# A change to a kernel

A Trainium2 kernel in Tile for eight cores. Each change is traced through the code before it is run; then its result is given, and at the end why.

## The inputs

From the reference program:

~~~python
D_MODEL = 1024
BATCH = 1
SEQ = 1024
DEPTH = 1
DEC_BATCH = 1
DEC_SEQ = 256
PAST_LEN = 128
F32 = jnp.float32
HEAD_DIM = 64
MIX_WIDTH = D_MODEL
N_HEADS_A = MIX_WIDTH // (2 * HEAD_DIM)
WIDTH_A = N_HEADS_A * HEAD_DIM
N_HEADS_B = MIX_WIDTH // (2 * HEAD_DIM)
N_KV_B = N_HEADS_B // 4
WIDTH_B = N_HEADS_B * HEAD_DIM
KV_WIDTH_B = N_KV_B * HEAD_DIM
IN_COLS = 3 * WIDTH_A + WIDTH_B + 2 * KV_WIDTH_B
SPLITS = (WIDTH_A, 2 * WIDTH_A, 3 * WIDTH_A, 3 * WIDTH_A + WIDTH_B, 3 * WIDTH_A + WIDTH_B + KV_WIDTH_B)
DILATED_PATTERNS = ((128, 1), (512, 4), (2048, 16))
ROPE_THETA = 500000.0
ROPE_DIMS_A = HEAD_DIM // 4
AXIAL_THETA = 10000.0
GRID_W = 64
Q_BLOCK = 128
N_GROUPS = 4
EXPERTS_PER_GROUP = 8
N_EXPERTS = N_GROUPS * EXPERTS_PER_GROUP
TOP_K_IN_GROUP = 2
D_EXPERT = D_MODEL // 2
MOE_BLOCK = 128
EPS = 1e-6
NEG = -1e30
kernel_name = 'hybrid_dilated_axial_hmoe_encoder'
_drawn_inputs = setup_float32
def setup_float32(seed: int = 0) -> dict:
    key = jax.random.key(0)
    ks = jax.random.split(key, 26)
    D = D_MODEL
    nrm = jax.random.normal
    return {
        'x_prompt': nrm(ks[0], (BATCH, SEQ, D), F32),
        'x_sample': nrm(ks[1], (DEC_BATCH, DEC_SEQ, D), F32),
        'c_prompt': nrm(ks[2], (BATCH, D), F32),
        'c_sample': nrm(ks[3], (DEC_BATCH, D), F32),
        'ln1_g': 1.0 + 0.05 * nrm(ks[4], (DEPTH, D), F32),
        'ln2_g': 1.0 + 0.05 * nrm(ks[5], (DEPTH, D), F32),
        'w_ada': 0.5 * D ** -0.5 * nrm(ks[6], (DEPTH, D, 6 * D), F32),
        'b_ada': 0.02 * nrm(ks[7], (DEPTH, 6 * D), F32),
        'w_in': D ** -0.5 * nrm(ks[8], (DEPTH, D, IN_COLS), F32),
        'w_out': MIX_WIDTH ** -0.5 * nrm(ks[9], (DEPTH, MIX_WIDTH, D), F32),
        'qn_g': 1.0 + 0.05 * nrm(ks[10], (DEPTH, HEAD_DIM), F32),
        'kn_g': 1.0 + 0.05 * nrm(ks[11], (DEPTH, HEAD_DIM), F32),
        'on_a_g': 1.0 + 0.05 * nrm(ks[12], (DEPTH, WIDTH_A), F32),
        'on_b_g': 1.0 + 0.05 * nrm(ks[13], (DEPTH, WIDTH_B), F32),
        'w_rg': D ** -0.5 * nrm(ks[14], (DEPTH, D, N_GROUPS), F32),
        'b_rg': 0.01 * nrm(ks[15], (DEPTH, N_GROUPS), F32),
        'w_re': D ** -0.5 * nrm(ks[16], (DEPTH, D, N_EXPERTS), F32),
        'b_re': 0.01 * nrm(ks[17], (DEPTH, N_EXPERTS), F32),
        'w1': D ** -0.5 * nrm(ks[18], (DEPTH, N_EXPERTS, D, D_EXPERT), F32),
        'w3': D ** -0.5 * nrm(ks[19], (DEPTH, N_EXPERTS, D, D_EXPERT), F32),
        'w2': D_EXPERT ** -0.5 * nrm(ks[20], (DEPTH, N_EXPERTS, D_EXPERT, D), F32),
        'lnf_g': 1.0 + 0.05 * nrm(ks[21], (D,), F32),
        'w_adaf': 0.5 * D ** -0.5 * nrm(ks[22], (D, 2 * D), F32),
        'b_adaf': 0.02 * nrm(ks[23], (2 * D,), F32),
    }
def setup_float32(seed=0):
    import zlib
    import numpy as np
    out = dict(_drawn_inputs(seed))
    spreads = {}
    factors = {'ln1_g': 4.974,
     'ln2_g': 3.299,
     'qn_g': 8.0,
     'kn_g': 8.0,
     'on_a_g': 4.43,
     'on_b_g': 4.625,
     'b_rg': 37.895,
     'b_re': 8.0}
    for name, (base, spread) in spreads.items():
        noise = np.random.default_rng([zlib.crc32(name.encode()), seed]).standard_normal(out[name].shape)
        drawn = base * np.exp(spread * noise) if base else spread * noise
        out[name] = jnp.asarray(drawn.astype(out[name].dtype))
    for name, factor in factors.items():
        out[name] = (out[name] * factor).astype(out[name].dtype)
    return out
def setup_inputs():
    return {k: jnp.asarray(v).astype(jnp.bfloat16) for k, v in setup_float32(0).items()}
~~~

## The kernel

This version passes the check below. Parts that the changes do not touch are left out, as marked.

~~~python
import numpy as np
import concourse.bass as bass
from concourse import mybir
from concourse.kernels.custom_comms.mesh import (
    tile_mesh_allgather_device as mesh_ag,
    tile_mesh_alltoall_device as mesh_a2a,
)
from concourse.replica_groups import get_dma_mask_from_physical, logical_to_physical_core_id
from concourse.libnrt import PhysicalAddress
F32 = mybir.dt.float32
BF16 = mybir.dt.bfloat16
F16 = mybir.dt.float16
# ... lines 13 to 18 left out
RG = [list(range(8))]
AXES = ("core_a", "core_b", "hbm")
EPS = 1e-6
def input_shard_spec():
    e = (None, AXES, None, None)
    return {"w1": e, "w3": e, "w2": e}
def _tables():
# ... lines 26 to 34 left out
    cc, sc = tab(tok % 64, 32, f(10000.0))
    cb = np.concatenate([cr, cr, cc, cc], -1)
# ... lines 37 to 57 left out
def kernel(tc, ins, outs):
# ... lines 59 to 63 left out
    V, S, G, T = nc.vector, nc.scalar, nc.gpsimd, nc.tensor
    def rsqrt(out, in0, scale, eps):
        V.tensor_scalar(out=out, in0=in0, scalar1=scale, scalar2=eps, op0=ALU.mult, op1=ALU.add)
        S.activation(out=out, in_=out, func=ACT.Sqrt)
        V.reciprocal(out=out, in_=out)
    def newton(y, v, t, eng):
        V.tensor_scalar(out=y.bitcast(I32), in0=v.bitcast(I32), scalar1=1, scalar2=None, op0=ALU.logical_shift_right)
        V.tensor_scalar(out=y.bitcast(I32), in0=y.bitcast(I32), scalar1=-1.0, scalar2=1597463007.0, op0=ALU.mult, op1=ALU.add)
        for _ in range(3):
            if eng is V:
                V.scalar_tensor_tensor(out=t, in0=y, scalar=-0.5, in1=y, op0=ALU.mult, op1=ALU.mult)
                V.tensor_tensor(out=t, in0=t, in1=v, op=ALU.mult)
                V.scalar_tensor_tensor(out=y, in0=t, scalar=1.5, in1=y, op0=ALU.add, op1=ALU.mult)
            else:
                eng.tensor_tensor(out=t, in0=y, in1=y, op=ALU.mult)
                eng.tensor_tensor(out=t, in0=t, in1=v, op=ALU.mult)
                eng.tensor_scalar(out=t, in0=t, scalar1=-0.5, scalar2=1.5, op0=ALU.mult, op1=ALU.add)
                eng.tensor_tensor(out=y, in0=y, in1=t, op=ALU.mult)
    h2all = nc.dram_tensor("h2all", [1280, 1024], F16)
    pbuf = nc.dram_tensor("pbuf", [1408, 1024], BF16)
    from contextlib import ExitStack
    with ExitStack() as top:
        pp = top.enter_context(tc.tile_pool(name="pp", bufs=1))
# ... lines 87 to 92 stand in the diff
            return ps.tile(shape, dt, tag="o", name="ps_o")
        qk_cm = tc.tile_pool(name="qk", bufs=1)
        qk = qk_cm.__enter__()
        p1_cm = tc.tile_pool(name="p1", bufs=1)
        p1 = p1_cm.__enter__()
        misc = pp.tile([128, 129], F32, name="misc")
        nc.scalar.dma_start(out=misc[:], in_=misc_d[:, 0:129])
        ct = pp.tile([128, 2, 8], BF16, name="ct")
        nc.sync.dma_start(out=ct[:, 0, :], in_=ins["c_prompt"][0].rearrange("(p k) -> p k", k=8))
# ... lines 102 to 110 left out
        pid = nc.sync.partition_id()
# ... lines 112 to 114 left out
        def load_mod(q):
            src = w_ada if q < 6 else w_adaf
            base = (q if q < 6 else q - 6) * 1024
            nc.sync.dma_start(out=wa[:, :, q, :], in_=src[:, :, ds(pid * 128 + base, 128)])
        vrow = pp.tile([24, 128], BF16, name="vrow")
        V.memset(vrow[:], 0.0)
        r128 = lambda a: a.rearrange("(r j) -> r j", j=128)
        nc.sync.dma_start(out=vrow[0:6, :], in_=ins["b_ada"][0].rearrange("(q n) -> q n", n=1024)[:, ds(pid * 128, 128)])
        nc.sync.dma_start(out=vrow[6:8, :], in_=ins["b_adaf"].rearrange("(q n) -> q n", n=1024)[:, ds(pid * 128, 128)])
# ... lines 124 to 129 left out
        kv = pid // 4
        def load_W():
            for i, off in enumerate((pid * 64, pid * 64 + 512, pid * 64 + 1536, kv * 64 + 2048, pid * 64 + 1024, kv * 64 + 2176)):
# ... lines 133 to 138 left out
        identF = misc[:, 0:128]
# ... lines 140 to 145 left out
        gown = pp.tile([64, 2], BF16, name="gown")
        for h, name in enumerate(("on_a_g", "on_b_g")):
            nc.sync.dma_start(out=gown[:, h : h + 1], in_=ins[name][0][ds(pid * 64, 64)].rearrange("(j o) -> j o", o=1))
        gsc = pp.tile([65, 2], F32, name="gsc")
        G.memset(gsc[:], 1.0)
        G.tensor_copy(out=gsc[0:64, :], in_=gown[:])
        rope = p1.tile([128, rope_np.shape[1]], F32, name="rope")
        nc.sync.dma_start(out=rope[:], in_=rope_d[:, :])
        gq = p1.tile([128, 2, 64], BF16, name="gq")
        nc.sync.dma_start(out=gq[:, 0, :], in_=ins["qn_g"][0:1, :].to_broadcast([128, 64]))
        nc.sync.dma_start(out=gq[:, 1, :], in_=ins["kn_g"][0:1, :].to_broadcast([128, 64]))
# ... lines 157 to 160 left out
        Wr = pp.tile([128, 8, 36], BF16, name="Wr")
        nc.sync.dma_start(out=Wr[:, :, 0:4], in_=ins["w_rg"][0].rearrange("(k p) n -> p k n", p=128))
        nc.sync.dma_start(out=Wr[:, :, 4:36], in_=ins["w_re"][0].rearrange("(k p) n -> p k n", p=128))
        brow = pp.tile([1, 36], BF16, name="brow")
# ... lines 165 to 167 left out
        tc.keep_in_program_order(G.memset(zero[:], 0.0))
        for i in range(11):
            nc.sync.dma_start(out=pbuf[i * 128 : (i + 1) * 128, :], in_=zero[:])
        identB = pp.tile([128, 128], BF16, name="identB")
        V.tensor_copy(out=identB[:], in_=identF)
        identH = pp.tile([128, 128], F16, name="identH")
        V.tensor_copy(out=identH[:], in_=identF)
        triH = pp.tile([128, 128], F16, name="triH")
        G.tensor_copy(out=triH[:], in_=triF)
        iotaH = pp.tile([128, 128], F16, name="iotaH")
        G.tensor_copy(out=iotaH[:], in_=iotaF)
        onesH = pp.tile([128, 128], F16, name="onesH")
# ... lines 180 to 183 left out
        V.tensor_copy(out=selH[:], in_=selF)
        tselH = pp.tile([12, 4, 80], F16, name="tselH")
        G.tensor_copy(out=tselH[:].rearrange("p q t -> p (q t)"), in_=tselF)
        tg = pp.tile([128, 10, 4, 3], F16, name="tg")
        G.tensor_copy(out=tg[:, :, :, 0], in_=tokidF.unsqueeze(2).to_broadcast([128, 10, 4]))
        cf = pp.tile([128, 16], F32, name="cf")
        ctv = ct[:].rearrange("p s k -> p (s k)")
        S.activation(out=cf[:], in_=ctv, func=ACT.Exp, scale=-1.0)
        V.tensor_scalar_add(cf[:], cf[:], 1.0)
        V.reciprocal(out=cf[:], in_=cf[:])
# ... lines 194 to 196 left out
        V.tensor_copy(out=cs4[:, :, 0:2], in_=cfv)
# ... lines 198 to 201 left out
        V.tensor_copy(out=vec[:], in_=pv[:])
        modc = pp.tile([128, 8, 8, 2], F32, name="modc")
        def do_mod(q0, q1):
# ... lines 205 to 212 left out
            pr = ps_o([2 * n, 128])
# ... lines 214 to 225 left out
        SH1, SC1, G1, SH2, SC2, G2, SHF, SCF = range(8)
# ... lines 227 to 257 left out
        V.tensor_copy(out=gqf[:, 0, :], in_=gq[:, 0, :])
# ... lines 259 to 262 left out
        V.tensor_copy(out=sv[:, :, 0, :], in_=gv[:, :, 1, :])
        V.tensor_copy(out=sv[:, :, 1, :], in_=gv[:, :, 0, :])
# ... lines 265 to 287 left out
        def rope_calc(t0):
# ... lines 289 to 321 left out
            pr = proj[:, t0:t1, 0:256].rearrange("p t (h g d) -> p t h g d", h=2, g=2)
            stg = qk.tile([128, n, 2, 3, 2, 64], F16, tag="stg", bufs=2, name="stg")
            for h in range(2):
# ... lines 325 to 330 left out
                G.tensor_copy(out=stg[:, :, h, 1, 1, :], in_=stg[:, :, h, 1, 0, :])
            vv = proj[:, t0:t1, 256:384]
            S.copy(out=vh[:, t0:t1, :], in_=vv)
            G.tensor_tensor(out=vl[:, t0:t1, :], in0=vv, in1=vh[:, t0:t1, :], op=ALU.subtract)
            return stg
        def rope_T(t0, stg):
            t1 = t0 + 2
            for h in range(2):
# ... lines 339 to 342 left out
                (S.copy if h else V.tensor_copy)(out=qs[h][:, :, t0 * 128 : t1 * 128], in_=pt[:].rearrange("p a t q -> p a (t q)"))
        order = tc.manual_schedule(engines={mybir.EngineType.PE})
# ... lines 345 to 354 left out
        shh = pp.tile([128, 8, 2], F16, name="shh")
        shl = pp.tile([128, 8, 2], F16, name="shl")
        V.tensor_copy(out=shh[:], in_=modc[:, :, SH1, :])
        V.tensor_sub(shl[:], modc[:, :, SH1, :], shh[:])
        pb = ps_o([2, 384])
# ... lines 360 to 364 left out
        brh = pp.tile([2, 384], F16, name="brh")
        brl = pp.tile([2, 384], F16, name="brl")
        V.tensor_copy(out=brh[:], in_=pb[:])
# ... lines 368 to 371 left out
        for s in range(2):
            pbb = ps_o([128, 384])
            T.matmul(pbb[:], lhsT=selH[:, s * 128 : (s + 1) * 128], rhs=brh[:], start=True, stop=False)
            T.matmul(pbb[:], lhsT=selH[:, s * 128 : (s + 1) * 128], rhs=brl[:], start=False, stop=True)
            S.copy(out=biasb[:, s, :], in_=pbb[:])
# ... lines 377 to 394 left out
        xown = pp.tile([128, 8, 160], BF16, name="xown")
        nc.sync.dma_start(out=xown[:, :, 0:128], in_=xT[:, :, ds(pid * 128, 128)])
        nc.sync.dma_start(out=xown[:, :, 128:160], in_=xT[:, :, ds(pid * 32 + 1024, 32)])
# ... lines 398 to 406 left out
        qkv_out(8, pq)
        rope_T(4, st4)
        mallH = qk.tile([12, 1024], F16, name="mallH")
        S.copy(out=mallH[:], in_=mall[:].rearrange("a r c -> a (r c)"))
        use_mod(2, 8, mall)
        a2 = gain(SC2, 16, "a2")
        st6 = rope_calc(6)
        st8 = rope_calc(8)
# ... lines 415 to 426 stand in the diff
                    nc.sync.dma_start(out=t[:, e, c : c + kk // 4], in_=src[:, c : c + kk // 4])
            return t
        late = top.enter_context(tc.tile_pool(name="late", bufs=1, side="right", reuse_waits="tile"))
        wl_cm = tc.tile_pool(name="wl", bufs=1, side="right", reuse_waits="tile")
        wl = wl_cm.__enter__()
        wo_cm = tc.tile_pool(name="wo", bufs=1, side="right", reuse_waits="tile")
        wo = wo_cm.__enter__()
        at_cm = tc.tile_pool(name="at", bufs=1, reuse_waits="tile")
        at = at_cm.__enter__()
        Wst = []
        for h in range(2):
            t = wo.tile([128, 8, 1024], BF16, name=f"Wout{h}")
            src = ins["w_out"][0][h * 512 : (h + 1) * 512, :].rearrange("(r j) n -> j r n", j=64)
            for r in range(0, 8, 2):
                for d in range(2):
                    nc.sync.dma_start(out=t[d * 64 : d * 64 + 64, r : r + 2], in_=src[:, r : r + 2])
            Wst.append(t)
# ... lines 444 to 459 stand in the diff
                for m in range(8):
                    T.matmul(pc2[:], lhsT=sh2[:, hl, m, :], rhs=Wr[:, m, :], start=False, stop=(hl == 1 and m == 7))
            crow = pp.tile([2, 2, 36], F16, name="crow")
            V.tensor_copy(out=crow[:, 0], in_=pc2[:])
            V.tensor_tensor(out=crow[:, 1], in0=pc2[:], in1=crow[:, 0], op=ALU.subtract)
            pcb = ps_o([128, 2, 36])
            for s in range(2):
                for hl in range(2):
# ... lines 468 to 474 stand in the diff
        def make_row(q, eng):
            pt = ps_s()
            for c in range(2):
                T.matmul(pt[0:80, c * 512 : (c + 1) * 512], lhsT=tselH[:, q, :], rhs=mallR[:, c * 512 : (c + 1) * 512], start=True, stop=True)
            if q == 2:
                V.scalar_tensor_tensor(out=rowb[:, q, :], in0=pt[0:80, :], scalar=1.0, in1=lnfb[:], op0=ALU.add, op1=ALU.mult)
            else:
                eng(out=rowb[:, q, :], in_=pt[0:80, :])
        osend = [at.tile([65, 8, 160], F32, name=f"osend{h}") for h in range(2)]
        lnfb = late.tile([80, 1024], BF16, name="lnfb")
        nc.sync.dma_start(out=lnfb[:], in_=ins["lnf_g"].rearrange("(o n) -> o n", o=1).to_broadcast([80, 1024]))
        epsT = late.tile([128, 1], F32, name="epsT")
        G.memset(epsT[:], EPS)
        onesF = at.tile([128, 128], F32, name="onesF")
        G.memset(onesF[:], 1.0)
        class Q:
            def __init__(self, n, h, t0, i, nk):
                self.n, self.h, self.t0, self.i, self.nk, self.L = n, h, t0, i, nk, nk * 128
            def scores(self):
                h, t0, L = self.h, self.t0, self.L
                self.sc = ps_s()
                qt = slice((t0 + self.i) * 128, (t0 + self.i + 1) * 128)
                for c in range(0, L, 512):
                    w = min(512, L - c)
                    kk = slice(t0 * 128 + c, t0 * 128 + c + w)
                    T.matmul(self.sc[:, c : c + w], lhsT=qs[h][:, 0, qt], rhs=qs[h][:, 2, kk], start=True, stop=False)
                    T.matmul(self.sc[:, c : c + w], lhsT=qs[h][:, 1, qt], rhs=qs[h][:, 2, kk], start=False, stop=True)
            def rowmax(self):
                L = self.L
                self.nm = at.tile([128, 1], F32, tag="nm", bufs=4, name="nm")
                if self.h == 0:
                    mx = at.tile([128, 1], F32, tag="mx", bufs=4, name="mx")
                    sm = at.tile([128, 1024], F32, tag="sm", bufs=2, name="sm")
                    mo = 896 - self.i * 128
                    V.tensor_tensor_reduce(
                        out=sm[:, :L], in0=self.sc[:, :L], in1=mask[:, mo : mo + L], scale=1.0, scalar=-3.0e38, op0=ALU.add, op1=ALU.max, accum_out=mx[:]
                    )
                    self.src = sm
                    V.tensor_scalar_mul(self.nm[:], mx[:], -1.0)
                else:
                    self.src = self.sc
                    V.tensor_reduce(out=self.nm[:], in_=self.sc[:, :L], axis=AX.X, op=ALU.max, negate=True)
            def exp(self):
                self.den = at.tile([128, 1], F32, tag="den", bufs=5, name="den")
                self.p = at.tile([128, 1024], F16, tag="p", bufs=3, name="p")
                S.activation(out=self.p[:, : self.L], in_=self.src[:, : self.L], func=ACT.Exp, bias=self.nm[:], accum_out=self.den[:])
            def inv(self):
                V.reciprocal(out=self.den[:], in_=self.den[:])
# ... lines 523 to 526 left out
            def evac(self):
                self.pT = at.tile([128, 8, 128], F16, tag="pT", bufs=3, name="pT")
                f = S.copy if self.n % 2 else V.tensor_copy
                f(out=self.pT[:, 0 : self.nk], in_=self.pt[:, 0 : self.nk])
            def pv(self):
                hs = slice(self.h * 64, self.h * 64 + 64)
                self.po = ps_o([128, 64])
# ... lines 534 to 536 left out
            def norm(self):
                self.ob = at.tile([128, 65], F32, tag="osb", bufs=4, name="osb")
                V.tensor_scalar_mul(self.ob[:, 0:64], self.po[:], self.den[:])
            def square(self):
                jk = at.tile([128, 64], F32, tag="jk", bufs=1, name="jk")
                S.activation(out=jk[:], in_=self.ob[:, 0:64], func=ACT.Square, accum_out=self.ob[:, 64:65])
            def send(self):
                pt = ps_o([65, 128])
                T.transpose(pt[:], self.ob[:], identF)
                t = self.t0 + self.i
                if t < 8:
                    out, src = osend[self.h][:, t, 0:128], pt[:]
                else:
                    out, src = osend[self.h][:, (t - 8) * 4 : (t - 7) * 4, 128:160], pt[:].rearrange("p (r i) -> p r i", i=32)
                S.activation(out=out, in_=src, func=ACT.Copy, scale=gsc[:, self.h : self.h + 1])
        x2T = late.tile([128, 8, 160], F32, name="x2T")
        class P:
            def __init__(self, h):
                self.h = h
            def exchange(self):
                self.orec = at.tile([65, 8, 160], F32, tag="orec", name="orec")
                mesh_a2a(tc, self.orec[:], osend[self.h][:], replica_groups=RG)
            def split(self):
                o = self.orec
                self.o16 = at.tile([128, 8, 160], F16, tag=("gr" if self.h else "o16"), name="o16")
                if self.h == 0:
                    self.sr = at.tile([65, 160], F32, tag="sr", name="sr")
                    V.tensor_reduce(out=self.sr[64:65, :], in_=o[64:65].rearrange("p r t -> p t r"), axis=AX.X, op=ALU.add)
# ... lines 565 to 569 left out
                for rs in (slice(0, 4), slice(4, 8)):
                    S.copy(out=self.o16[0:64, rs], in_=o[0:64, rs])
                    V.tensor_tensor(out=self.o16[64:128, rs], in0=o[0:64, rs], in1=self.o16[0:64, rs], op=ALU.subtract)
            def rms_row(self):
                if self.h:
                    return
                pss = ps_o([128, 160])
                T.matmul(pss[:], lhsT=onesF[64:65, :], rhs=self.sr[64:65, :], start=True, stop=True)
                v, self.ro, t = (at.tile([128, 160], F32, tag=n, name=n) for n in ("rv", "ro", "rt"))
                V.tensor_scalar(out=v[:], in0=pss[:], scalar1=1.0 / 512, scalar2=EPS, op0=ALU.mult, op1=ALU.add)
                newton(self.ro[:], v[:], t[:], G)
            def rms_tok(self):
                v = at.tile([128, 2], F32, tag="rv2", name="rv2")
                G.memset(v[:], 1.0)
                S.activation(out=v[:, 0:1], in_=self.ss[:, 0:1], func=ACT.Sqrt, scale=1.0 / 512, bias=epsT[:])
                S.activation(out=v[0:32, 1:2], in_=self.ss[0:32, 1:2], func=ACT.Sqrt, scale=1.0 / 512, bias=epsT[0:32])
                V.reciprocal(out=v[:], in_=v[:])
                self.dg = at.tile([128, 160], F32, tag="rv", name="dg")
                V.tensor_scalar_mul(self.dg[:, 0:128], identF, v[:, 0:1])
                V.tensor_scalar_mul(self.dg[0:32, 128:160], identF[0:32, 0:32], v[0:32, 1:2])
# ... lines 590 to 592 left out
                T.matmul(self.ro[:, 128:160], lhsT=onesF[0:32, :], rhs=self.dg[0:32, 128:160], start=True, stop=True)
            def gains(self):
                ro = self.ro
                self.gr = at.tile([128, 8, 160], F32, tag=("osend0" if self.h else "gr"), name="gr")
                for s, (c0, c1) in enumerate(((0, 128), (128, 160))):
                    n = c1 - c0
                    (V if self.h else G).tensor_tensor(
                        out=self.gr[:, :, c0:c1],
                        in0=modc[:, :, G1, s : s + 1].to_broadcast([128, 8, n]),
# ... lines 602 to 611 stand in the diff
                        T.matmul(self.pj[:, m - m0, :], lhsT=Wst[self.h][:, r, m * 128 : (m + 1) * 128], rhs=self.o16[:, r, :], start=(r == 0), stop=(r == 7))
            def add(self):
                ms, gr = self.ms, self.gr
                V.tensor_tensor(out=gr[:, ms], in0=self.pj[:], in1=gr[:, ms], op=ALU.mult)
                V.tensor_tensor(out=x2T[:, ms], in0=gr[:, ms], in1=(x2T if self.h else xown)[:, ms], op=ALU.add)
        tiles = [(0, 0, i, 8) for i in range(2)] + [(h, 8, i, 2) for h in range(2) for i in range(2)]
        tiles += [(0, 0, i, 8) for i in range(2, 8)] + [(1, 0, i, 8) for i in range(8)]
        tiles = [Q(n, *a) for n, a in enumerate(tiles)]
        N = len(tiles)
        P0, P1 = P(0), P(1)
        ET = mybir.EngineType
        w3 = None
        with tc.manual_schedule(engines={ET.PE, ET.Activation, ET.DVE}):
            for j in range(N + 4):
                at_ = lambda d: tiles[j - d] if 0 <= j - d < N else None
                if at_(4):
                    at_(4).square()
# ... lines 629 to 636 left out
                if j == 18:
                    P0.split()
# ... lines 639 to 641 left out
                    at_(0).rowmax()
                if at_(1):
                    at_(1).inv()
                if at_(3):
                    at_(3).norm()
                if at_(4):
                    at_(4).send()
                if j == 18:
                    P0.rms_row()
# ... lines 651 to 668 stand in the diff
            x2h = at.tile([128, 8, 160], F16, tag="sm", bufs=2, name="x2h")
            x2la = at.tile([128, 2, 8, 160], F16, tag="osend1", name="x2la")
            x2l, x2a = x2la[:, 0], x2la[:, 1]
            part = ps_t([128, 3, 76], F32)
            xqt = xsq[:].rearrange("p m (q t) -> p m t q", t=2)
            def after(m0, m1):
                ms = slice(m0, m1)
                last = m1 == 8
                if not last:
                    S.activation(out=xsq[:, ms], in_=x2T[:, ms], func=ACT.Square)
                S.copy(out=x2h[:, ms], in_=x2T[:, ms])
                if last:
                    G.tensor_tensor(out=xsq[:, ms], in0=x2T[:, ms], in1=x2T[:, ms], op=ALU.mult)
                (V if last else G).tensor_tensor(out=x2l[:, ms], in0=x2T[:, ms], in1=x2h[:, ms], op=ALU.subtract)
                for s, (c0, c1) in enumerate(((0, 128), (128, 160))):
                    V.tensor_tensor(out=x2a[:, ms, c0:c1], in0=x2T[:, ms, c0:c1], in1=a2[:, ms, s : s + 1].to_broadcast([128, m1 - m0, c1 - c0]), op=ALU.mult)
            def router_mm(g):
                m0, m1 = groups[g]
                def squares():
                    for j in range(2):
                        for m in range(m0, m1):
                            f = dict(start=m == m0, stop=m == m1 - 1)
                            T.matmul(part[:, g, j : j + 1], lhsT=xsq[:, m, j * 32 : j * 32 + 128], rhs=onesB[:, 0:1], **f)
                        for m in range(m0, m1):
                            f = dict(start=m == m0, stop=m == m1 - 1)
                            T.matmul(part[0:80, g, 74 + j : 75 + j], lhsT=xqt[:, m, j, :], rhs=onesB[:, 0:1], **f)
                def logits():
                    n = m1 - m0
                    for j in range(2):
                        i = 0
                        for m, k in [(m, k) for k in (0, 1) for m in range(m0, m1)] + [(m, 2) for m in range(m0, m1)]:
                            a, hl = ((x2h, 0), (x2h, 1), (x2l, 0))[k]
                            T.matmul(part[:, g, 2 + j * 36 : 38 + j * 36], lhsT=a[:, m, j * 32 : j * 32 + 128], rhs=aWr[:, hl, j, m, :], start=(i == 0), stop=(i == 3 * n - 1))
                            i += 1
                if m1 == 8:
# ... lines 704 to 709 left out
            for i, g in enumerate(groups):
                P1.mm(*g, hook=None if i else P1.rms_spread)
                if i == 0:
                    P1.gains()
                P1.add()
# ... lines 715 to 718 left out
            sums, r2 = late.tile([128, 76], F32, name="sums"), late.tile([128, 4], F32, name="r2")
            pl = sums[:, 2:74].rearrange("p (j e) -> p j e", j=2)
            G.memset(r2[:], 1.0)
            V.tensor_reduce(out=sums[:, 0:74], in_=part[:, :, 0:74].rearrange("p g c -> p c g"), axis=AX.X, op=ALU.add)
            V.tensor_reduce(out=sums[0:80, 74:76], in_=part[0:80, :, 74:76].rearrange("p g c -> p c g"), axis=AX.X, op=ALU.add)
            S.activation(out=r2[:, 0:2], in_=sums[:, 0:2], func=ACT.Sqrt, scale=1.0 / 1024, bias=epsT[:])
            S.activation(out=r2[0:80, 2:4], in_=sums[0:80, 74:76], func=ACT.Sqrt, scale=1.0 / 1024, bias=epsT[0:80])
            V.reciprocal(out=r2[:], in_=r2[:])
            hv = x2a.rearrange("p m (q t) -> p m t q", t=2)
            pth = []
            for t in range(2):
                pt = ps.tile([80, 8, 128], F16, tag="s", name="ps_h")
                for m in range(8):
                    T.transpose(pt[:, m, :], hv[:, m, t, :], identH[:])
                pth.append(pt[:].rearrange("p m d -> p (m d)"))
        wo_cm.__exit__(None, None, None)
        at_cm.__exit__(None, None, None)
        qk_cm.__exit__(None, None, None)
        wl2 = top.enter_context(tc.tile_pool(name="wl2", bufs=1, reuse_waits="tile"))
        mo = top.enter_context(tc.tile_pool(name="mo", bufs=2, reuse_waits="tile"))
# ... lines 739 to 745 stand in the diff
        G.tensor_copy(out=foldB[:], in_=foldF[:])
        x2k = kp.tile([80, 2, 1024], F16, name="x2k")
        x2v = x2T[:].rearrange("p m (q t) -> p m t q", t=2)
        def keep_x2(t):
            pt = ps_s()
            for m in range(8):
                T.transpose(pt[0:80, m * 128 : (m + 1) * 128], x2v[:, m, t, :], identF)
            S.copy(out=x2k[:, t, :], in_=pt[0:80, :])
        sm1 = lambda name, n=1: mid.tile([128, 2, n], F32, name=name)
        lg, gmax, gd, pen, ge, gs = sm1("lg", 36), sm1("gmax"), sm1("gd", 4), sm1("pen", 4), sm1("ge", 4), sm1("gs")
        em, m1, o1, em2, m2, o2, dd, e2, w1g, w2g = (
            sm1(n, k) for n, k in (("em", 32), ("m1", 1), ("o1", 32), ("em2", 32), ("m2", 1), ("o2", 32), ("dd", 1), ("e2", 1), ("w1g", 1), ("w2g", 1))
# ... lines 758 to 762 left out
        wide = lambda a, n: a[:].to_broadcast([128, 2, n])
        router = tc.manual_schedule(engines={ET.PE, ET.Activation, ET.DVE})
        router.__enter__()
        S.activation(out=hrow[:, 0, :], in_=pth[0], func=ACT.Copy, scale=r2[0:80, 2:3])
        S.activation(out=warm[:], in_=identF[0:1, 0:1], func=ACT.Exp)
        for j in range(2):
            V.scalar_tensor_tensor(out=lg[:, j, :], in0=pl[:, j, :], scalar=r2[:, j : j + 1], in1=cbias[:, j, :], op0=ALU.mult, op1=ALU.add)
        V.tensor_reduce(out=gmax[:], in_=gl, axis=AX.X, op=ALU.max)
        V.tensor_tensor(out=gd[:], in0=gl, in1=wide(gmax, 4), op=ALU.subtract)
        S.activation(out=ge[:], in_=gd[:], func=ACT.Exp)
        V.tensor_scalar(out=pen[:], in0=gd[:], scalar1=0.0, scalar2=-1e30, op0=ALU.is_lt, op1=ALU.mult)
        V.tensor_tensor(out=em[:].rearrange("p j (g e) -> p j g e", g=4), in0=el, in1=pen[:].unsqueeze(3).to_broadcast([128, 2, 4, 8]), op=ALU.add)
        V.tensor_reduce(out=m1[:], in_=em[:], axis=AX.X, op=ALU.max)
        V.tensor_tensor(out=o1[:], in0=em[:], in1=wide(m1, 32), op=ALU.is_equal)
        V.scalar_tensor_tensor(out=em2[:], in0=o1[:], scalar=-2e30, in1=em[:], op0=ALU.mult, op1=ALU.add)
        V.tensor_reduce(out=m2[:], in_=em2[:], axis=AX.X, op=ALU.max)
        V.tensor_sub(dd[:], m2[:], m1[:])
        S.activation(out=e2[:], in_=dd[:], func=ACT.Exp)
        V.tensor_tensor(out=o2[:], in0=em2[:], in1=wide(m2, 32), op=ALU.is_equal)
        V.tensor_reduce(out=gs[:], in_=ge[:], axis=AX.X, op=ALU.add)
        V.tensor_tensor(out=hrow[:, 0, :], in0=hrow[:, 0, :], in1=rowb[:, 3, :], op=ALU.add)
        S.activation(out=hrow[:, 1, :], in_=pth[1], func=ACT.Copy, scale=r2[0:80, 3:4])
        V.scalar_tensor_tensor(out=w1g[:], in0=e2[:], scalar=1.0, in1=gs[:], op0=ALU.add, op1=ALU.mult)
        V.reciprocal(out=w1g[:], in_=w1g[:])
        V.tensor_mul(w2g[:], w1g[:], e2[:])
        V.tensor_tensor(out=o1[:], in0=o1[:], in1=wide(w1g, 32), op=ALU.mult)
        V.tensor_tensor(out=o2[:], in0=o2[:], in1=wide(w2g, 32), op=ALU.mult)
        V.tensor_add(o1[:], o1[:], o2[:])
        pg = ps_o([32, 256])
        for j in range(2):
            T.transpose(pg[:, j * 128 : (j + 1) * 128], o1[:, j, :], identF)
        V.tensor_copy(out=gts[:, 0:128], in_=pg[:, 0:128])
        V.tensor_copy(out=gts[:, 128:160], in_=pg[:, 224:256])
        V.tensor_tensor(out=hrow[:, 1, :], in0=hrow[:, 1, :], in1=rowb[:, 3, :], op=ALU.add)
        keep_x2(0)
        router.__exit__(None, None, None)
        gtr = mid.tile([4, 8, 160], F32, name="gtr")
        h2v = h2all[:, :].rearrange("(r q t) d -> t r q d", q=80, t=2)
        with tc.collective(replica_groups=RG, shared_outs=[h2all[:, :], gtr[:]], sems=3) as cc:
            rows = dict(repeat="R p c -> S R p c")
            i0 = cc.remote_dma_broadcast_einops(h2v[0], hrow[:, 0, :], remote_sem=cc.sems[0], **rows)
            i1 = cc.remote_dma_broadcast_einops(gtr[:], gts[:], remote_sem=cc.sems[1], rearrange="R (S e) t -> S e R t")
            i2 = cc.remote_dma_broadcast_einops(h2v[1], hrow[:, 1, :], remote_sem=cc.sems[2], **rows)
            cc.wait_inc(cc.sems[1], i1, acquire=[gtr[:]])
            cc.wait_inc(cc.sems[0], i0, acquire=[h2all[:, :]])
            cc.wait_inc(cc.sems[2], i2, acquire=[h2all[:, :]])
        mkc = pp.tile([128, 10, 4], F16, name="mkc")
        pos = pp.tile([128, 10, 4], F16, name="pos")
        neg = mid.tile([128, 10, 4], F16, name="neg")
        cnt4 = pp.tile([1, 4], F32, name="cnt4")
        cntf = pp.tile([1, 1], F32, name="cntf")
        cnt = pp.tile([1, 1], U32, name="cnt")
        flat = lambda a: a.rearrange("p j e -> p (j e)")
        place = tc.manual_schedule(engines={ET.PE, ET.Activation, ET.DVE})
        place.__enter__()
        pgt = ps_o([128, 10, 4])
        gflat = gtr[:].rearrange("e r t -> e (r t)")
        for j in range(10):
            T.transpose(pgt[:, j, :], gflat[:, j * 128 : (j + 1) * 128], identF[0:4, 0:4])
        V.tensor_scalar(out=mkc[:], in0=pgt[:], scalar1=0.0, scalar2=None, op0=ALU.is_gt)
        V.tensor_scalar(out=neg[:], in0=mkc[:], scalar1=-4096.0, scalar2=4096.0, op0=ALU.mult, op1=ALU.add)
        V.tensor_copy(out=tg[:, :, :, 1], in_=pgt[:])
        V.tensor_copy(out=tg[:, :, :, 2], in_=mkc[:])
        pp_ = ps_o([128, 10, 4])
        T.matmul(flat(pp_[:]), lhsT=triH[:], rhs=flat(mkc[:]), start=True, stop=False)
        for j in range(9):
            T.matmul(pp_[:, j + 1 : 10, :], lhsT=onesH[:], rhs=mkc[:, j, :].unsqueeze(1).to_broadcast([128, 9 - j, 4]), start=False, stop=(j == 8))
        V.tensor_tensor(out=pos[:], in0=pp_[:], in1=neg[:], op=ALU.add)
        make_row(0, S.copy)
        place.__exit__(None, None, None)
        mid_cm.__exit__(None, None, None)
        def count():
            pc = ps_t([1, 40], F32)
            T.matmul(pc[:], lhsT=onesH[:, 0:1], rhs=flat(mkc[:]), start=True, stop=True)
            V.tensor_reduce(out=cnt4[:], in_=pc[:].rearrange("p (j e) -> p e j", e=4), axis=AX.X, op=ALU.add)
# ... lines 838 to 841 left out
        class Slots:
            def __init__(self):
                self.pidx = ps_o([128, 4, 3])
# ... lines 845 to 847 left out
            def find(self, e):
                sall = mo.tile([128, 10, 128], F16, name="sall")
                V.tensor_tensor(
                    out=sall[:],
                    in0=iotaH[:].unsqueeze(1).to_broadcast([128, 10, 128]),
                    in1=pos[:, :, e : e + 1].to_broadcast([128, 10, 128]),
# ... lines 854 to 859 left out
                self.xe[e] = mo.tile([128, 1024], F16, name="xe", bufs=4)
                G.indirect_dma_start(out=self.xe[e][:], out_offset=None, in_=h2all[:, :], in_offset=IO(ap=self.gidx[:, e : e + 1], axis=0))
            def targets(self):
                ix, sif = self.ix, self.sif
                V.tensor_scalar(out=sif[:], in0=ix[:, :, 2], scalar1=-1.0, scalar2=padF, op0=ALU.add, op1=ALU.mult)
                V.tensor_sub(sif[:], ix[:, :, 0], sif[:])
                V.tensor_copy(out=self.sidx[:], in_=sif[:])
        class Expert:
            def __init__(self, sl, e):
                self.sl, self.e = sl, e
            def flip(self):
                pt = ps_t([128, 8, 128], F16)
                for m in range(8):
# ... lines 873 to 898 stand in the diff
        def experts(mid_work=None):
            with tc.manual_schedule(engines={ET.PE, ET.Activation, ET.DVE}):
                sl = Slots()
                sl.find(0)
                if mid_work:
                    mid_work[0]()
                for e in range(1, 3):
                    sl.find(e)
# ... lines 907 to 911 left out
            with tc.manual_schedule(engines={ET.PE, ET.Activation, ET.DVE}):
                x[0].a()
                x[1].flip()
                x[0].b()
                x[1].a()
                x[2].flip()
                x[1].b()
                x[0].down()
                x[2].a()
                x[3].flip()
# ... lines 922 to 929 stand in the diff
            count()
            keep_x2(1)
        over = experts((early, lambda: nc.values_load(cnt[0:1, 0:1], min_val=0, max_val=1280)))
        with tc.If(over > 128):
# ... lines 934 to 940 stand in the diff
            inc = [
                cc.remote_dma_broadcast_einops(arec[t][:], pv2[:, t, :], remote_sem=cc.sems[t], rearrange="R (S g q) c -> S (R q) g c", sizes=dict(g=5, q=16))
                for t in range(2)
            ]
            for t in range(2):
# ... lines 946 to 983 stand in the diff
~~~

## The check

Each version is built for the chip and then run in the instruction-level simulator with its race detector on. The run must end, and the outputs must be finite and agree with the reference within bounds. A version can fail by a data race, a semaphore race, a deadlock, NaN or inf, wrong values, a read of memory that it has not written, or a refusal by the build. The simulator fills memory that was never written with NaN and refuses most reads of bytes that still belong to an earlier tile. Tile gives a tile its slot at its first write; tiles of one tag take their slots in the order in which the code first writes them, while other ready work may be reordered; a deadlock over slots is found when the kernel is built.

## Change 1, to the kernel above

~~~diff
--- before.py
+++ after.py
@@ -87,6 +87,8 @@
         ps = top.enter_context(tc.psum_pool(name="ps", bufs=2))
         def ps_s():
             return ps.tile([128, 1024], F32, tag="s", name="ps_s")
+        def ps_s3(shape, dt=F32):
+            return ps.tile(shape, dt, tag="s", name="ps_s3")
         def ps_t(shape, dt):
             return ps.tile(shape, dt, tag="t", name="ps_t")
         def ps_o(shape, dt=F32):
@@ -415,12 +417,13 @@
         warm = pp.tile([1, 1], F32, name="warm")
         tc.keep_in_program_order(S.activation(out=warm[:], in_=identF[0:1, 0:1], func=ACT.Exp))
         p1_cm.__exit__(None, None, None)
-        def wload(pool, name, inner, late=False):
+        def wload(pool, name, inner, late=None):
             t = pool.tile([128, 4, 4096 // inner, inner], BF16, name="sb_" + name)
             kk = 4096 // inner
-            if late:
+            if late is not None:
                 for e in range(4):
-                    tc.keep_in_program_order(G.memset(t[:, e].rearrange("p (c k) n -> p c k n", c=4)[:, :, 0, 0:2], 0.0))
+                    edge = t[0:64, e].rearrange("p (c k) n -> p c k n", c=4)[:, :, 0, 0:2]
+                    tc.keep_in_program_order(G.tensor_copy(out=edge, in_=late[0:64, 0:4, 0:2]))
             for e in range(4):
                 src = ins[name][0][e].rearrange("(k p) n -> p k n", p=128)
                 for c in range(0, kk, kk // 4):
@@ -444,16 +447,17 @@
         w1 = wload(wl, "w1", 512)
         rope_T(6, st6)
         order.__exit__(None, None, None)
+        aWr = late.tile([128, 2, 2, 8, 36], F16, name="aWr")
+        sh2 = pp.tile([128, 2, 8, 2], F16, name="sh2")
+        def fold_router():
+            awf = at.tile([128, 2, 8, 36], F32, tag="sm", bufs=2, name="awf")
+            for s in range(2):
+                G.tensor_tensor(out=awf[:, s], in0=Wr[:], in1=a2[:, :, s : s + 1].to_broadcast([128, 8, 36]), op=ALU.mult)
+            G.tensor_copy(out=aWr[:, 0], in_=awf[:])
+            G.tensor_tensor(out=aWr[:, 1], in0=awf[:], in1=aWr[:, 0], op=ALU.subtract)
+            G.tensor_copy(out=sh2[:, 0], in_=modc[:, :, SH2, :])
+            G.tensor_tensor(out=sh2[:, 1], in0=modc[:, :, SH2, :], in1=sh2[:, 0], op=ALU.subtract)
         def make_router():
-            aWr = late.tile([128, 2, 2, 8, 36], F16, name="aWr")
-            awf = at.tile([128, 2, 8, 36], F32, tag="sm", bufs=2, name="awf")
-            sh2 = pp.tile([128, 2, 8, 2], F16, name="sh2")
-            for s in range(2):
-                V.tensor_tensor(out=awf[:, s], in0=Wr[:], in1=a2[:, :, s : s + 1].to_broadcast([128, 8, 36]), op=ALU.mult)
-            V.tensor_copy(out=aWr[:, 0], in_=awf[:])
-            V.tensor_tensor(out=aWr[:, 1], in0=awf[:], in1=aWr[:, 0], op=ALU.subtract)
-            V.tensor_copy(out=sh2[:, 0], in_=modc[:, :, SH2, :])
-            V.tensor_tensor(out=sh2[:, 1], in0=modc[:, :, SH2, :], in1=sh2[:, 0], op=ALU.subtract)
             pc2 = ps_o([2, 36])
             T.matmul(pc2[:], lhsT=onesB[0:1, 0:2], rhs=brow[:], start=True, stop=False)
             for hl in range(2):
@@ -468,7 +472,7 @@
                     T.matmul(pcb[:, s, :], lhsT=selH[:, s * 128 : (s + 1) * 128], rhs=crow[:, hl], start=(hl == 0), stop=(hl == 1))
             cbias = late.tile([128, 2, 36], F32, name="cbias")
             V.tensor_copy(out=cbias[:], in_=pcb[:])
-            return aWr, cbias
+            return cbias
         rowb = late.tile([80, 4, 1024], F16, name="rowb")
         mallR = rowb[0:12, 1, :]
         G.tensor_copy(out=mallR, in_=mallH[:])
@@ -602,10 +606,12 @@
                         in1=ro[:, c0:c1].unsqueeze(1).to_broadcast([128, 8, n]),
                         op=ALU.mult,
                     )
-            def mm(self, m0, m1, hook=None):
-                self.ms = slice(m0, m1)
-                self.pj = ps_o([128, m1 - m0, 160])
-                for m in range(m0, m1):
+            def mm(self, m0, m1, which=None, hook=None, psum=None):
+                which = range(m0, m1) if which is None else which
+                if m0 in which:
+                    self.pj = (psum or (ps_o if self.h else ps_s3))([128, m1 - m0, 160])
+                    self.ms = slice(m0, m1)
+                for m in which:
                     if hook and m == m0 + 1:
                         hook()
                     for r in range(8):
@@ -651,18 +657,25 @@
                     P0.gains()
                 if at_(1):
                     at_(1).flip()
-                if j == 20:
-                    aWr, cbias = make_router()
+                if j == 4:
+                    fold_router()
+                if j == 10:
+                    cbias = make_router()
+                if j == N:
+                    P0.mm(0, 3, (0,))
+                if j == N + 2:
+                    P0.mm(0, 3, (1, 2))
                 if j == 15:
                     P0.exchange()
-                    w3 = wload(wl, "w3", 512, late=True)
+                    w3 = wload(wl, "w3", 512, late=P0.orec)
             P1.exchange()
             S.activation(out=warm[:], in_=identF[0:1, 0:1], func=ACT.Sqrt)
-            for g in ((0, 3), (3, 6), (6, 8)):
-                P0.mm(*g)
-                if g[0] == 0:
-                    make_row(3, S.copy)
-                P0.add()
+            P0.add()
+            P0.mm(3, 6)
+            P0.add()
+            make_row(3, S.copy)
+            P0.mm(6, 8, psum=ps_o)
+            P0.add()
             P1.split()
             P1.rms_tok()
             xsq = at.tile([128, 8, 160], BF16, tag="sm", bufs=2, name="xsq")
@@ -739,7 +752,7 @@
         kp = top.enter_context(tc.tile_pool(name="kp", bufs=1, reuse_waits="tile"))
         mid_cm = tc.tile_pool(name="mid", bufs=1, reuse_waits="tile")
         mid = mid_cm.__enter__()
-        w2 = wload(wl2, "w2", 1024, late=True)
+        w2 = wload(wl2, "w2", 1024, late=P1.orec)
         foldF = kp.tile([128, 144], F32, name="foldF")
         nc.sync.dma_start(out=foldF[:], in_=misc_d[:, 971:1115])
         foldB = kp.tile([128, 144], BF16, name="foldB")
@@ -873,26 +886,26 @@
                     T.transpose(pt[:, m, :], self.sl.xe[self.e][:, m * 128 : (m + 1) * 128], identH[:])
                 self.xeT = mo.tile([128, 8, 128], F16, name="xeT")
                 (V.tensor_copy if self.e else S.copy)(out=self.xeT[:], in_=pt[:])
-            def up(self, w):
-                pd = ps_o([128, 4, 128])
-                for m in range(4):
+            def up(self, w, pd, ms):
+                for m in ms:
                     for k in range(8):
                         T.matmul(pd[:, m, :], lhsT=w[:, self.e, k, m * 128 : (m + 1) * 128], rhs=self.xeT[:, k, :], start=(k == 0), stop=(k == 7))
-                return pd
             def a(self):
-                pd = self.up(w1)
+                pd = ps_o([128, 4, 128])
+                self.up(w1, pd, range(4))
                 self.sil = mo.tile([128, 4, 128], F32, name="sil")
                 S.activation(out=self.sil[:], in_=pd[:], func=ACT.Silu)
             def b(self):
-                pd = self.up(w3)
+                pd = ps_o([128, 4, 128])
                 self.ac = mo.tile([128, 4, 128], F16, name="ac")
-                V.tensor_tensor(out=self.ac[:], in0=pd[:], in1=self.sil[:], op=ALU.mult)
+                for m in (slice(0, 2), slice(2, 4)):
+                    self.up(w3, pd, range(m.start, m.stop))
+                    V.tensor_tensor(out=self.ac[:, m], in0=pd[:, m], in1=self.sil[:, m], op=ALU.mult)
             def down(self):
                 e, sl = self.e, self.sl
                 py = ps_s()
-                for n in range(2):
-                    for k in range(4):
-                        T.matmul(py[:, n * 512 : (n + 1) * 512], lhsT=self.ac[:, k, :], rhs=w2[:, e, k, n * 512 : (n + 1) * 512], start=(k == 0), stop=(k == 3))
+                for n, k in [(n, k) for ks in ((0, 1), (2, 3)) for n in range(2) for k in ks]:
+                    T.matmul(py[:, n * 512 : (n + 1) * 512], lhsT=self.ac[:, k, :], rhs=w2[:, e, k, n * 512 : (n + 1) * 512], start=(k == 0), stop=(k == 3))
                 ys = mo.tile([128, 1024], BF16, name="ys")
                 S.activation(out=ys[:], in_=py[:], func=ACT.Copy, scale=sl.ix[:, e, 1:2])
                 G.indirect_dma_start(out=pbuf[:, :], out_offset=IO(ap=sl.sidx[:, e : e + 1], axis=0), in_=ys[:], in_offset=None, compute_op=ALU.add)
@@ -922,8 +935,8 @@
                 x[2].b()
                 x[1].down()
                 x[3].a()
+                x[2].down()
                 x[3].b()
-                x[2].down()
                 x[3].down()
             return res
         def early():
@@ -934,7 +947,9 @@
             with tc.For_i(0, 9):
                 V.tensor_scalar_add(pos[:], pos[:], -128.0)
                 experts()
-        fi = top.enter_context(tc.tile_pool(name="fi", bufs=1))
+        wl_cm.__exit__(None, None, None)
+        fi = top.enter_context(tc.tile_pool(name="fi", bufs=1, side="right"))
+        yall = [fi.tile([80, 8, 1024], BF16, name=f"yall{t}") for t in range(2)]
         arec = [fi.tile([128, 5, 1024], BF16, name=f"arec{t}") for t in range(2)]
         pv2 = pbuf[0:1280, :].rearrange("(sq t) d -> sq t d", t=2)
         with tc.collective(replica_groups=RG, shared_outs=[a[:] for a in arec], sems=2) as cc:
@@ -946,38 +961,45 @@
                 cc.wait_inc(cc.sems[t], inc[t], acquire=[arec[t][:]])
         fs = fi.tile([80, 2], F32, name="fs")
         jk = fi.tile([80, 1024], BF16, name="jk")
-        yb = h2all[:, :].bitcast(BF16)
-        y2 = yb.rearrange("(r q t) d -> t r q d", q=80, t=2)
-        with tc.collective(replica_groups=RG, shared_outs=[yb], sems=2) as cc:
+        x3 = [fi.tile([80, 1024], F16, name=f"x3{t}") for t in range(2)]
+        yo = [fi.tile([80, 1024], BF16, name=f"yo{t}") for t in range(2)]
+        def gather(t):
+            for c in (slice(0, 512), slice(512, 1024)):
+                pr = ps_o([80, 512])
+                for g in range(5):
+                    T.matmul(pr[:], lhsT=foldB[:, 64 - 16 * g : 144 - 16 * g], rhs=arec[t][:, g, c], start=(g == 0), stop=(g == 4))
+                V.tensor_tensor(out=x3[t][:, c], in0=pr[:], in1=rowb[:, 0, c], op=ALU.mult)
+        def square(t):
+            V.tensor_tensor(out=x3[t][:], in0=x3[t][:], in1=x2k[:, t, :], op=ALU.add)
+            S.activation(out=jk[:], in_=x3[t][:], func=ACT.Square, accum_out=fs[:, t : t + 1])
+            S.activation(out=fs[:, t : t + 1], in_=fs[:, t : t + 1], func=ACT.Sqrt, scale=1.0 / 1024, bias=epsT[0:80])
+            V.tensor_tensor(out=x3[t][:], in0=x3[t][:], in1=rowb[:, 2, :], op=ALU.mult)
+        def finish(t):
+            V.reciprocal(out=fs[:, t : t + 1], in_=fs[:, t : t + 1])
+            V.tensor_scalar_mul(x3[t][:], x3[t][:], fs[:, t : t + 1])
+            V.tensor_tensor(out=yo[t][:], in0=x3[t][:], in1=rowb[:, 1, :], op=ALU.add)
+        with tc.collective(replica_groups=RG, shared_outs=[y[:] for y in yall], sems=2) as cc:
             with tc.manual_schedule(engines={ET.PE, ET.Activation, ET.DVE}):
-                S.activation(out=warm[:], in_=identF[0:1, 0:1], func=ACT.Sqrt)
+                tc.keep_in_program_order(S.activation(out=warm[:], in_=identF[0:1, 0:1], func=ACT.Sqrt))
                 make_row(2, S.copy)
                 make_row(1, S.copy)
+                for t in range(2):
+                    V.memset(yall[t][:], 0.0)
+                gather(0)
+                square(0)
+                gather(1)
+                finish(0)
+                square(1)
+                finish(1)
             for t in range(2):
-                x3 = fi.tile([80, 1024], F16, tag="x3", name="x3")
-                with tc.manual_schedule(engines={ET.PE, ET.Activation, ET.DVE}):
-                    for c in (slice(0, 512), slice(512, 1024)):
-                        pr = ps_o([80, 512])
-                        for g in range(5):
-                            T.matmul(pr[:], lhsT=foldB[:, 64 - 16 * g : 144 - 16 * g], rhs=arec[t][:, g, c], start=(g == 0), stop=(g == 4))
-                        V.tensor_tensor(out=x3[:, c], in0=pr[:], in1=rowb[:, 0, c], op=ALU.mult)
-                    V.tensor_tensor(out=x3[:], in0=x3[:], in1=x2k[:, t, :], op=ALU.add)
-                    S.activation(out=jk[:], in_=x3[:], func=ACT.Square, accum_out=fs[:, t : t + 1])
-                    S.activation(out=fs[:, t : t + 1], in_=fs[:, t : t + 1], func=ACT.Sqrt, scale=1.0 / 1024, bias=epsT[0:80])
-                    V.tensor_tensor(out=x3[:], in0=x3[:], in1=rowb[:, 2, :], op=ALU.mult)
-                    V.reciprocal(out=fs[:, t : t + 1], in_=fs[:, t : t + 1])
-                    yo = fi.tile([80, 1024], BF16, name=f"yo{t}")
-                    V.scalar_tensor_tensor(out=yo[:], in0=x3[:], scalar=fs[:, t : t + 1], in1=rowb[:, 1, :], op0=ALU.mult, op1=ALU.add)
                 for arm in tc.SwitchCoreId([ET.Pool], n=128):
                     rank = arm.logical % 8
                     first = arm.logical - rank
                     home = logical_to_physical_core_id(first)
                     route = lambda r: get_dma_mask_from_physical(logical_to_physical_core_id(first + r), home)
                     to = PhysicalAddress.from_phys(home)
-                    cc.remote_dma(y2[t, rank], yo[:], remote_sem=cc.sems[t], pid=to.pnc, routing_id=to.rid, dma_engine_mask=route(rank))
+                    cc.remote_dma(yall[t][:, rank, :], yo[t][:], remote_sem=cc.sems[t], pid=to.pnc, routing_id=to.rid, dma_engine_mask=route(rank))
                     if rank == 0:
-                        cc.wait_inc(cc.sems[t], sum(route(r).bit_count() for r in range(8)), acquire=[yb])
-                src = yb.rearrange("(r q t) d -> t r q d", q=80, t=2)[t]
-                nc.sync.dma_start(out=outs[0][0].rearrange("(r q t) d -> t r q d", q=64, t=2)[t], in_=src[:, 0:64])
-                nc.scalar.dma_start(out=outs[1][0].rearrange("(r q t) d -> t r q d", q=16, t=2)[t], in_=src[:, 64:80])
-        wl_cm.__exit__(None, None, None)
+                        cc.wait_inc(cc.sems[t], sum(route(r).bit_count() for r in range(8)), acquire=[yall[t][:]])
+                nc.sync.dma_start(out=outs[0][0].rearrange("(r q t) d -> t q r d", q=64, t=2)[t], in_=yall[t][0:64])
+                nc.sync.dma_start(out=outs[1][0].rearrange("(r q t) d -> t q r d", q=16, t=2)[t], in_=yall[t][64:80])
~~~

### Trace

1. The diff, in order.
   - `ps_s3`: a shaped PSUM tile on tag "s".
   - `wload`: the edge memset becomes a GpSimd `tensor_copy` reading `late[0:64, 0:4, 0:2]`, on 64 partitions.
   - `fold_router` takes the router folding to GpSimd; `aWr` and `sh2` are declared outside; `make_router` returns `cbias` only.
   - `P.mm` gains `which` and `psum`.
   - Loop: `fold_router` at j=4, `make_router` at j=10, `P0.mm` pieces at j=N and N+2, w3 gated by `P0.orec`.
   - After the loop, the P0 groups and `make_row(3)` are reordered.
   - w2 is gated by `P1.orec`.
   - Experts: `b` and `down` are split, and `x[2].down()` precedes `x[3].b()`.
   - Tail: `wl` closes early, `fi` goes right, the gather lands in SBUF tiles `yall`, and `yall` gets a memset.

2. `wload` shapes. For w3, `inner` = 512, so `t[0:64, e]` is [64, 8, 512], viewed as [64, 4, 2, 512]; the edge is [64, 4, 2]. `orec[0:64, 0:4, 0:2]` is also [64, 4, 2]. For w2, 4 rows split as 4x1 and the edge has the same shape. F32 SBUF to BF16 SBUF on GpSimd touches no PSUM. Does every DMA meet an edge? w3 chunks start at c = 0, 2, 4, 6 and w2 chunks at 0..3, and each holds one edge. The DMAs overwrite all edges, so no activation value survives in a weight.

3. w3's source. `P0.exchange()` assigns `self.orec` one line before `wload(..., late=P0.orec)`, and `mesh_a2a` writes it. `P1.orec` shares tag "orec" with one slot and is written after the loop, behind these copies and `P0.split`. Nothing in P0's exchange needs w3, so no cycle appears.

4. w2's source. `w2 = wload(wl2, "w2", 1024, late=P1.orec)` stands after `at_cm.__exit__`. Could w2 lie over `orec` and wait on its own copy? w2 takes 4·4·1024·2 = 32768 B from where `qk` began. The printed part of `qk` includes two `stg` slots of 2·2·3·2·64·2 = 3072 B and `mallH` of 2048 B; the rest is left out. In `at`, `osend0` and `osend1` (5120 B each), `onesF`, and the "sm", "p" and "pT" tags are all declared before `orec`. An overlap with w2 therefore looks unlikely, but `kp`, `mid` or `mo` tiles may cover those bytes. If releases are generated over all accessors, their first writes wait for this read. How a tile used after its pool closed is treated is not settled by the printed lines; this remains a risk.

5. `fold_router`. `awf` is 2·8·36·4 = 2304 B in tag "sm" (4096 B slots). By j=4, tiles 0 to 3 have taken "sm"; tiles 4 and 5 have h=1 and take none. `awf` waits for tile 2's exp, and tile 7's `sm` waits for GpSimd to finish `awf`. GpSimd needs only `Wr`, `a2` and `modc`, all produced earlier. `sh2` is written at j=4 and read by `make_router` at j=10; `aWr` is read after the loop. Names resolve.

6. `make_router` at j=10. Do `pc2` and `pcb` on tag "o" collide with live `po` tiles? At the former j=20, tile 16 was being sent and tile 17 normed; at j=10 these are tiles 6 and 7. The tag "o" traffic around the call has the same shape, and `rms_row` at j=18 no longer lies near it. `crow` on VectorE depends on PE work issued just before it. This closes.

7. `P0.mm`. N = 2+4+6+8 = 20. At j=20, `mm(0, 3, (0,))` allocates [128, 3, 160] F32: 1920 B, one bank. Since `scores` stops at j=19, tag "s" has no new score tile. At j=22, `which` = (1, 2) lacks 0, so `pj` and `ms` persist. By the Trainium skill's PSUM page a first matmul clears the bank's written bits but not its data; m=0 had already finished its eight-term group, so its sums stay. `P0.o16` dates from j=18.
   Then `P0.add()` frees that slot, `mm(3, 6)` uses the other, and `make_row(3)` needs the first, already drained by the first add. `mm(6, 8)` uses tag "o". Columns 0..7 of `x2T` are each written once. `P1.mm(*g, hook=...)` takes `which=None` and keeps `ps_o`.

8. Experts. `pd` is 4·128·4 = 2048 B, one bank. VectorE reads `pd[:, 0:2]` while PE goes on to m=2: a bank conflict? Tile serialises same-bank pairs of two engines within a tensor, so PE waits. In `down` the order is (n,k) = (0,0),(0,1),(1,0),(1,1),(0,2),(0,3),(1,2),(1,3); n=0 and n=1 lie in separate banks, so the interleaved groups do not clear one another. `ac` has two slots and `x[2].down` frees one before `x[3].b` needs another.

9. `fi`. The right side holds `late`, then `wl` (w1 and w3, 64 KiB), with `wo` already closed. `fi` holds `yall` 32768 + `arec` 20480 + `jk` 2048 + `x3` 4096 + `yo` 4096 = 63488 B plus the small `fs`, within 65536 B. Order of closing on that side is right.

10. Tail arithmetic. `gather(t)` writes both halves of `x3[t]`; `square` adds, takes the root of the mean square and multiplies by row 2; `finish` inverts, scales and adds row 1. `(x3·row2)/rms + row1` equals the former fused form. The output views run q, r, d on both sides: [64, 8, 1024] and [16, 8, 1024].

11. `yall` writers. Non-root ranks read it in the final DMAs, so their bytes come from `V.memset(yall[t][:], 0.0)`. On rank 0, eight ranks write `yall[t][:, rank, :]` by `remote_dma`. What orders rank 0's memset before those writes? The memset is traced after `with tc.collective(..., shared_outs=[y[:] for y in yall], sems=2) as cc:` has opened and handed the buffers to the peers. A peer's send waits for its own `yo[t]` and for rank 0's permission. `wait_inc` on rank 0 orders only later readers after arrival.

12. Does another line close it? Within rank 0 the memset precedes its own `gather(0)` on VectorE, but no printed line makes a peer wait for that memset: `yo` on rank 3 depends on rank 3's `arec`, whose senders finished before this block. If permission is given at entry, rank 0's memset and rank 3's remote write into `yall[0][:, 3, :]` are unordered. In the former code nothing local wrote `yb` inside its collective. Only permission given after the memset, say as late as the first `remote_dma`, would cover it, and no printed line shows that.

13. Weighing. PSUM, expert, router and space changes close. Two places remain: the read of `P1.orec` after its pool closed, and the memset of a shared output inside its collective. The second is the firmer: two cores write the same SBUF bytes with no printed wait between them, and the detector would likely report it. The forecast is a data race on `yall`, with a pass possible if permission is issued after the memset.

Verdict before the run: it fails with a data race (chance of passing: 42 in 100).

### Result

The version failed with a data race.

~~~text
concourse.bass_interp.WorkerRaceCondition: Worker process crashed during simulation: 1 (exit code 1)
Worker 1 raised bass_rust.RaceCondition: Multi-core race on yall0_3498: prior op issued by core 0, current op issued by core 2 (detected on core 0)
WRITE(yall0_3498) without proper synchronization with prior op WRITE(yall0_3498) which is core 0 DVE instruction #313, but this WRITE is only synchronized with core 0 DVE instructions through #311.
Prior Instruction I-3527 : DVE Memset wait:S[DMAHW0_88]>=208 out=[dt.uint32@yall0_3498_set:[[4096, 80], [1, 4096]]] mode=Const constant=0  update:S[DVE_88]++1 layer=timed_kernel
Current Instruction I-3580 :  PL RemoteDMAHostgenTriggerAnt wait:S[monotonic_255]>=R[Pool_monotonic_255_cnt] out=[dt.bfloat16@yall0_3498_set+2048:[[8192, 80], [1, 1024]]] in=[dt.bfloat16@yo0_3512_set:[[1024, 80], [1, 1024]]] local_sem_update=SyncUpdate(sync_type='semaphore', id=109, ant_name='DMAHOSTGEN0_88', update_mode='sem-add-imm', update_value=16, update_reg=None) dma_engine_masks=[65535] alu_ops=[0] n_srcs=[1] n_dsts=[1] dst_core_ids=[4] dst_routing_ids=[0] dst_write_sems=[102] dst_write_sem_names=['collective_1_88'] src_core_ids=[256] src_read_sems=[256] src_read_sem_names=['']  layer=t [cut]
Prior Instruction Traceback:
File "kernel.py", line 987, in kernel
V.memset(yall[t][:], 0.0)
Current Instruction Traceback:
File "kernel.py", line 1001, in kernel
cc.remote_dma(yall[t][:, rank, :], yo[t][:], remote_sem=cc.sems[t], pid=to.pnc, routing_id=to.rid, dma_engine_mask=route(rank))
~~~

## Trying a fix

Steps 11 and 12 found this. The prior write is core 0's `V.memset(yall[t][:], 0.0)`, DVE #313; core 2's `cc.remote_dma` into `yall0` at +2048, row 2 of 1024, is ordered only through #311. The memset must precede the collective's opening.

~~~diff
--- before.py
+++ after.py
@@ -979,4 +979,6 @@
             V.tensor_scalar_mul(x3[t][:], x3[t][:], fs[:, t : t + 1])
             V.tensor_tensor(out=yo[t][:], in0=x3[t][:], in1=rowb[:, 1, :], op=ALU.add)
+        for t in range(2):
+            V.memset(yall[t][:], 0.0)
         with tc.collective(replica_groups=RG, shared_outs=[y[:] for y in yall], sems=2) as cc:
             with tc.manual_schedule(engines={ET.PE, ET.Activation, ET.DVE}):
@@ -984,6 +986,4 @@
                 make_row(2, S.copy)
                 make_row(1, S.copy)
-                for t in range(2):
-                    V.memset(yall[t][:], 0.0)
                 gather(0)
                 square(0)
~~~

With both memsets ahead of the opening, the permission given to the peers should wait for them, as for any earlier local write of a shared output. The other ranks still read zeros. No tile or count is added, and the memsets wait only for earlier weight uses. What remains is a second fault in the tail that the race hid, such as the arrival count or the final reads. Chance of passing: 88 in 100.

The patched version passed the check.

The pass confirms that the race is gone and that no later fault in the tail showed; the patched version was not run on a chip. It cures the fault: both memsets stay and the peers' writes now come after them. Given up is the overlap of the memsets with the collective's opening. The forecast's "wait only for earlier weight uses" is a guess: the failing run printed one wait, `DMAHW0_88`, and no line gives its accesses.

## Why change 1 failed

The deciding rule comes from the failing run and the pass: a peer's remote write into a buffer of `shared_outs` is ordered behind what the receiving core did to that buffer before the collective was entered, and not behind a local write traced inside it with no wait between them. That the ready signal is given as of entry is likely, not printed.

Before the change nothing local wrote `yb` inside its collective, so no write could fall behind the permission.

On a chip no harm is shown, and none is ruled out.

The trace in hindsight. Steps 11 and 12 decided it, with the right pair of writers. The result settles their open doubt: permission did not wait for the first `remote_dma`.

Step 11 is false in "orders only later readers": `acquire=` holds this core's later reads and writes. Step 12 is loose in "whose senders finished before this block": that `wait_inc` executes nothing by itself, and arrival is assured at the latest before `gather` reads `arec`. Neither slip alters the finding.

Step 4's doubt over `late=P1.orec` rested on left-out allocations and on how a tile used after its pool closed is treated; the patched version keeps that line unchanged and passed, so it is no fault under this check. Step 7 took the place of `scores` from left-out lines.

To carry over. When a buffer in a collective's `shared_outs` gains a local write to bytes that peers also write, check that the write stands before the collective is entered, waits for the peers' arrival through `acquire=`, or is covered by something that the peers wait for before they write, because peers may be ordered only with what preceded entry.
